# A change to a kernel

A Trainium2 kernel in raw Bass. Each change is traced through the code before it is run; then its result is given, and at the end why.

## The inputs

From the reference program:

~~~python
D_MODEL = 2048
BATCH = 1
SEQ = 256
DEPTH = 1
DEC_BATCH = 8
DEC_SEQ = 4
PAST_LEN = 2048
PAGE_SIZE = 128
N_META = 16
D_CONV = D_MODEL
CONV_W = 3
GLA_HEADS = 4
GLA_DK = D_MODEL // 2 // GLA_HEADS
GLA_DV = D_MODEL // GLA_HEADS
GLA_HK = GLA_HEADS * GLA_DK
GLA_HV = GLA_HEADS * GLA_DV
GATE_RANK = 16
GATE_NORM = 16.0
CHUNK = 64
D_FF = 4 * D_MODEL
ALPHA = (2 * DEPTH) ** 0.25
BETA = (8 * DEPTH) ** -0.25
EPS = 1e-5
SPLITS = (D_CONV, D_CONV, D_CONV, GLA_HK, GLA_HK, GLA_HV, GLA_HV, GATE_RANK, D_MODEL, D_MODEL)
D_IN_PROJ = D_CONV * 3 + GLA_HK * 2 + GLA_HV * 2 + GATE_RANK + D_MODEL * 2
kernel_name = 'gated_conv_gla_hybrid_step'
_drawn_inputs = setup_inputs
def setup_inputs(seed: int = 0) -> dict:
    key = jax.random.key(seed)
    ks = jax.random.split(key, 20)
    f32 = jnp.float32
    n = lambda k, shape, s: jax.random.normal(k, shape, f32) * s
    return {
        'x_prompt': n(ks[0], (BATCH, SEQ, D_MODEL), 1.0),
        'x_sample': n(ks[1], (DEC_BATCH, DEC_SEQ, D_MODEL), 1.0),
        'state_conv': n(ks[2], (DEPTH, DEC_BATCH, CONV_W - 1, D_CONV), 1.0),
        'state_gla': n(ks[3], (DEPTH, DEC_BATCH, GLA_HEADS, GLA_DK, GLA_DV), 1.0),
        'meta': n(ks[4], (N_META, D_MODEL), 1.0),
        'ln_in_w': 1.0 + n(ks[5], (D_MODEL,), 0.02),
        'ln_in_b': n(ks[6], (D_MODEL,), 0.02),
        'w_in': n(ks[7], (DEPTH, D_MODEL, D_IN_PROJ), D_MODEL ** -0.5),
        'conv_w': n(ks[8], (DEPTH, CONV_W, D_CONV), CONV_W ** -0.5),
        'w_a2': n(ks[9], (DEPTH, GATE_RANK, GLA_HK), GATE_RANK ** -0.5),
        'b_a2': n(ks[10], (DEPTH, GLA_HK), 0.1),
        'gn_w': 1.0 + n(ks[11], (DEPTH, GLA_DV), 0.02),
        'w_o': n(ks[12], (DEPTH, D_MODEL, D_MODEL), BETA * D_MODEL ** -0.5),
        'ln1_w': 1.0 + n(ks[13], (DEPTH, D_MODEL), 0.02),
        'ln1_b': n(ks[14], (DEPTH, D_MODEL), 0.02),
        'w1': n(ks[15], (DEPTH, D_MODEL, D_FF), D_MODEL ** -0.5),
        'w2': n(ks[16], (DEPTH, D_FF, D_MODEL), BETA * D_FF ** -0.5),
        'ln2_w': 1.0 + n(ks[17], (DEPTH, D_MODEL), 0.02),
        'ln2_b': n(ks[18], (DEPTH, D_MODEL), 0.02),
    }
def setup_inputs(seed=0):
    import zlib
    import numpy as np
    out = dict(_drawn_inputs(seed))
    spreads = {}
    factors = {'gn_w': 8.0, 'ln1_b': 2.674, 'ln2_w': 2.819, 'ln2_b': 2.841}
    for name, (base, spread) in spreads.items():
        noise = np.random.default_rng([zlib.crc32(name.encode()), seed]).standard_normal(out[name].shape)
        drawn = base * np.exp(spread * noise) if base else spread * noise
        out[name] = __import__('jax').numpy.asarray(drawn.astype(out[name].dtype))
    for name, factor in factors.items():
        out[name] = (out[name] * factor).astype(out[name].dtype)
    return out
~~~

## The kernel

This version passes the check below. Parts that the changes do not touch are left out, as marked.

~~~python
from contextlib import ExitStack
import concourse.bass as bass
from concourse import mybir
F32 = mybir.dt.float32
F32R = mybir.dt.float32r
BF16 = mybir.dt.bfloat16
ALU = mybir.AluOpType
ACT = mybir.ActivationFunctionType
AX_X = mybir.AxisListType.X
P = 128
D = 2048
KT = D // P
META, SEQ = 16, 256
NSEQ, DSEQ = 8, 4
DEC = NSEQ * DSEQ
PROMPT = META + SEQ
T = PROMPT + DEC
N = T - META
HEADS, DK, DV = 4, 256, 512
DT = DK // P
RANK = 16
FF = 4 * D
CW = 3
EPS = 1e-5
ALPHA = 2.0 ** 0.25
GW = 512
NB = GW // P
UK = 2
UNITS = KT // UK
SLOTS = 4
# ... lines 31 to 34 left out
TT = 96
NTT = N // TT
# ... lines 37 to 39 left out
WG, WA, WGA, WGB = 5 * D, 6 * D, 6 * D + RANK, 7 * D + RANK
P_INW, P_INB, P_LW, P_LB, P_BA, P_GN, P_CW = 0, 16, 32, 48, 64, 72, 76
P_ALL = P_CW + CW * KT
LEVELS = [1, 2, 4, 8, 16, 32, 64]
USES = [
    ["z0", "lev_a0", "v0", "lev_b0", "o0", "o1", "o0T", "o1T", "tail"],
    ["z1", "lev_a1", "v1", "lev_b1", "s0", "d0", "d1", "d2", "s1", "d3", "d4", "d5", "s2", "d6", "d7"],
# ... lines 47 to 53 stand in the diff
          w_a2, b_a2, gn_w, w_o, ln1_w, ln1_b, w1, w2, ln2_w, ln2_b,
          y_prompt, y_sample, conv_prompt, gla_prompt, conv_sample, gla_sample):
    w_in, w_o, w1, w2 = w_in[0], w_o[0], w1[0], w2[0]
    with ExitStack() as ctx:
        scope = [ctx]
        def sb(name, shape, dt=F32):
            return scope[-1].enter_context(nc.sbuf_tensor(name, shape, dt))
        def sem(name):
            return ctx.enter_context(nc.semaphore(name))
# ... lines 63 to 65 left out
        x_hi = sb("x_hi", [P, KT, T], F32R)
        x_lo = sb("x_lo", [P, KT, T], F32R)
        mix = sb("mix", [P, KT, N])
        ident = sb("ident", [P, P])
        ones = sb("ones", [P, P])
        params = sb("params", [P, P_ALL])
# ... lines 72 to 77 stand in the diff
        stage = sb("stage", [P, NB, N])
        consts = ExitStack()
# ... lines 80 to 82 left out
        segmask = sb("segmask", [P, NSEQ])
        carry = sb("carry", [P, T], BF16)
        a1T = sb("a1T", [RANK, T])
        stT = sb("stT", [P, KT, NSEQ * 2])
        wa2 = sb("wa2", [RANK, HEADS * DK])
        q_dec = sb("q_dec", [P, DT, NSEQ + 2, 48])
        def phase(alloc):
            with ExitStack() as inner:
                scope.append(inner)
                got = alloc()
# ... lines 93 to 102 stand in the diff
                bT=sb("bT", [P, DT, T]), qh=sb("qh", [P, DT, CHUNK]), prod=sb("prod", [P, 4, CHUNK]),
                ktok=sb("ktok", [P, 2, DT, P]), kst=sb("kst", [P, DT, 96], F32R), vst=sb("vst", [P, NB, 96], F32R),
                V=sb("V", [P, NB, T]), F=sb("F", [P, NB, N]), kt2=sb("kt2", [16, DT, P]),
                kstk=sb("kstk", [96, DT, P]), kms=sb("kms", [96, 2, DT, P], F32R), tmpA=sb("tmpA", [P, CHUNK]),
                wa2h=sb("wa2h", [RANK, DK]),
# ... lines 108 to 126 left out
        bank = [ctx.enter_context(nc.psum_tensor(f"bank{n}", [P, 512], F32)) for n in range(NB)]
        gbank = [ctx.enter_context(nc.psum_tensor(f"gbank{n}", [P, 512], F32)) for n in range(4)]
# ... lines 129 to 133 left out
        bank_full = sem("bank_full")
        bank_free = [sem(f"bank_free{n}") for n in range(NB)]
        g_full = [sem(f"g_full{n}") for n in range(4)]
        g_free = [sem(f"g_free{n}") for n in range(4)]
        x_landed = [sem(f"x_landed{i}") for i in range(3)]
        prow_landed = sem("prow_landed")
        st_landed = sem("st_landed")
# ... lines 141 to 158 stand in the diff
        ln_ready = sem("ln_ready")
        b_ready = sem("b_ready")
# ... lines 161 to 185 left out
        s0_stored = [sem(f"s0_stored{s}") for s in range(S0_SLOTS)]
        s0_updated = sem("s0_updated")
        S_final = sem("S_final")
        S_stored = sem("S_stored")
        m_ready = sem("m_ready")
        tail_stored = sem("tail_stored")
# ... lines 192 to 209 left out
        nbias_step = sem("nbias_step")
        nbias_ready = sem("nbias_ready")
# ... lines 212 to 222 stand in the diff
            return BEFORE[k] + len(USES[k]) * h + USES[k].index(use)
# ... lines 224 to 232 stand in the diff
        def w1_group(b, j):
            return FF_G + 2 * NB * b + j
# ... lines 235 to 237 left out
        def alone(engine):
            engine.sem_inc(waits_alone, 1)
# ... lines 240 to 242 left out
        def split_hi(act, g, i, with_k=None):
            s = i % SLOTS
            act.wait_ge(raw_landed[s], landed(g, i))
            if with_k is not None:
                act.wait_ge(k_landed[s], 16 * (2 * with_k + 1 + i // SLOTS))
            if i >= SLOTS:
                act.wait_ge(units_used, (UNITS - 1) * g + i - SLOTS + 1)
            elif not (isinstance(g, int) and g == 0):
                if i < SLOTS - 1:
                    act.wait_ge(units_used, (UNITS - 1) * (g - 1) + i + SLOTS + 1)
                else:
                    act.wait_ge(bank_full, banks_full(g - 1, NB - 1))
            nc.scalar.activation(w_hi[:, s, :, :], raw[:, s, :, :], ACT.Copy).then_inc(hi_ready, 1)
# ... lines 256 to 260 left out
        def dense_group(pe, g, a_hi, a_lo, cols, operand=None, between=None):
            for i in range(UNITS):
# ... lines 263 to 266 left out
                for n in range(NB):
# ... lines 268 to 271 left out
                    for kk in range(UK):
                        kt = UK * i + kk
# ... lines 274 to 291 left out
        def transpose(out, in_, rows):
            return nc.tensor.transpose(out, in_, ident[0:rows, 0:rows])
        def row_transposes(pe, first, g):
            for n in range(NB):
                pe.wait_ge(bank_free[n], bank_frees(g))
# ... lines 297 to 304 left out
        def _(sp):
            sp.dma_start(xrow[0:META, 0, :], meta).then_inc(x_landed[0], 16)
            sp.dma_start(xrow[META:P, 0, :], x_prompt[0, 0:P - META, :]).then_inc(x_landed[0], 16)
# ... lines 308 to 313 stand in the diff
                alone(sp)
                sp.dma_start(raw[:, slot, :, :], src.rearrange("(k p) c -> p k c", p=P))\
# ... lines 316 to 319 left out
            with sp.Fori(0, HEADS) as h:
                for j, first in enumerate([CC, None, WV, CX, CB, WGA, WG, WGB]):
# ... lines 322 to 324 left out
                    for i in range(UNITS):
                        s, rows = i % SLOTS, slice(i * UK * P, (i + 1) * UK * P)
                        sp.wait_ge(lo_ready, UNITS * (HG * h + j) + i + 1)
# ... lines 328 to 338 left out
            for m, (t, c) in enumerate(PIECES):
                if (t, c) == POOL_PIECE:
                    sp.wait_ge(pool_piece_ready, 1)
                else:
                    sp.wait_ge(yb_ready, m + 1)
                a, e = t * TT, (t + 1) * TT
                n_prompt = min(e, SEQ) - a
                sp.dma_start(y_prompt[0, a:a + n_prompt, c], yrow[0:n_prompt, t, c]).then_inc(out_stored, 16)
# ... lines 347 to 349 left out
            sp.wait_ge(out_stored, 16 * 2 * (NTT + 1))
            for s in range(S0_SLOTS):
                sp.wait_ge(s0_stored[s], 1 + 16 * HEADS * len(range(s, NSEQ, S0_SLOTS)))
            sp.wait_ge(S_stored, 1 + 16 * HEADS)
            sp.wait_ge(tail_stored, 1 + 32 * HEADS)
        @block.tensor
        def _(pe):
            pe.wait_ge(ident_ready, 1)
            pe.wait_ge(prow_landed, 16 * 7)
            transpose(gbank[0][:, 0:P_ALL], prow[0:P_ALL, :], P_ALL).then_inc(g_full[0], 1)
            pe.wait_ge(st_landed, 16)
# ... lines 361 to 383 stand in the diff
                    out = gbank[k][0:w, m * w:(m + 1) * w]
# ... lines 385 to 389 left out
            def state_update(h, use, keys, vals):
                for d in range(DT):
                    pe.wait_ge(g_free[1 + d], g_available(h, 1 + d, use))
                    nc.tensor.matmul(gbank[1 + d][:, :], keys[:, d, :], vals, start=True, stop=True)\
                        .then_inc(g_full[1 + d], 1)
            def seq_read(h, i, first=False):
                s = i % S0_SLOTS
                pe.wait_ge(s0_landed[s], 16 * (len(range(s, NSEQ, S0_SLOTS)) * h + i // S0_SLOTS + 1))
# ... lines 398 to 400 left out
            def seq_write(h, i):
                pe.wait_ge(kms_ready, NSEQ * h + i + 1)
# ... lines 403 to 500 left out
            with pe.Fori(1, NB) as j:
                dense_group(pe, WO_G + j, f_hi, f_lo, MIX, mix_part,
                            between=lambda: row_transposes(pe, lambda t: G_END[t] + j - 1, WO_G + j - 1))
            row_transposes(pe, lambda t: G_END[t] + NB - 1, WO_G + NB - 1)
            for m, k in enumerate([3, 0]):
                pe.wait_ge(diag_ready, m + 1)
                pe.wait_ge(g_free[k], G_END[3] + 1 if k == 3 else G_END[0] + NB)
                for t in range(NTT):
                    last = nc.tensor.matmul(gbank[k][:, t * TT:(t + 1) * TT], ones[0:TT, :], diag[0:TT, m, t, :],
                                            start=True, stop=True)
                last.then_inc(g_full[k], 1)
            def up(b):
                with pe.Fori(0, NB) as j:
                    dense_group(pe, w1_group(b, j), x_hi, x_lo, OUT, lambda i: (x1_ready[i % 2], i // 2 + 1))
# ... lines 515 to 523 left out
            with pe.Fori(1, NB) as j:
                dense_group(pe, w2_group(LAST_B, j), f_hi, f_lo, MIX, down_part(LAST_B),
                            between=lambda: row_transposes(pe, lambda t: G_END[t] + used[t] + j - 1,
                                                           w2_group(LAST_B, j - 1)))
            row_transposes(pe, lambda t: G_END[t] + used[t] + NB - 1, END_G)
        @block.scalar
# ... lines 530 to 559 stand in the diff
                    nc.scalar.activation(dst(n), bank[n][:, 0:dst(n).shape[-1]], func,
                                         scale=(scale if n < DT else 1.0)).then_inc(bank_free[n], 1)
            def normalise(h, c, k, use, rows):
                act.wait_ge(g_full[k], g_filled(h, k, use))
                nc.scalar.activation(junk[0:rows, :], gbank[k][0:rows, :], ACT.Square,
                                     accum_out=ss[0:rows, c:c + 1]).then_inc(ss_ready, 1)
                act.wait_ge(rs_ready, 3 * h + c + 1)
                act.wait_ge(g_full[2], g_filled(h, 2, f"s{c}"))
                nc.scalar.activation(vtok[0:rows, c, :], gbank[k][0:rows, :], ACT.Copy,
                                     scale=rs[0:rows, c:c + 1]).then_inc(g_free[k], 1)
            def rows_back(h, k, use, w, skip, at):
                act.wait_ge(g_full[k], g_filled(h, k, use))
# ... lines 572 to 575 left out
            def exp_level(h, lv):
                act.wait_ge(dist_ready, 7 * h + lv + 1)
                nc.scalar.activation(lev[:, lv, :, :], lev[:, lv, :, :], ACT.Exp, scale=1.0 / 16).then_inc(exp_ready, 1)
            def store_state(h, i):
                s = i % S0_SLOTS
                act.wait_ge(g_free[2], g_emptied(h, 2, f"d{i}"))
                act.dma_start(gla_sample[0, i, bass.ds(h, 1), :, :].rearrange("o (d p) v -> p (o d) v", p=P),
                              S0[:, s, :, :]).then_inc(s0_stored[s], 16)
            with act.Fori(0, HEADS) as h:
                for j in range(HG):
                    g = HG * h + j
                    for i in range(SLOTS, UNITS):
# ... lines 588 to 590 left out
                        if j == 3 and i < 7:
                            lv = i - SLOTS
                            act.wait_ge(dist_ready, 7 * h + 4 + lv + 1)
                            nc.scalar.activation(lev[:, lv, :, 0:2 * CHUNK], lev[:, lv, :, 0:2 * CHUNK], ACT.Exp,
                                                 scale=1.0 / 16).then_inc(exp_ready, 1)
# ... lines 596 to 630 left out
                    if j == 0:
                        for d in range(DT):
                            act.wait_ge(g_full[d], g_filled(h, d, f"z{d}"))
                            nc.scalar.activation(lev[:, 2, d, :], gbank[d][:, 0:T], ACT.Identity,
                                                 bias=params[:, bass.ds(P_BA + DT * h + d, 1)]).then_inc(g_free[d], 1)
# ... lines 636 to 688 left out
            for i in range(UNITS):
                act.wait_ge(norm_ready, i + 1)
                for f in range(UK * i, UK * (i + 1)):
                    last = nc.scalar.activation(mix[:, f, :], mix[:, f, :], ACT.Identity,
                                                bias=params[:, P_LB + f:P_LB + f + 1],
                                                scale=params[:, P_LW + f:P_LW + f + 1])
# ... lines 695 to 731 left out
            for i in range(SLOTS, UNITS):
                split_hi(act, END_G, i)
# ... lines 734 to 737 left out
            nc.scalar.activation(yrow[0:TT, t, c], yrow[0:TT, t, c], ACT.Identity,
                                 bias=nbias[0:TT, t:t + 1], scale=rstd[0:TT, t:t + 1]).then_inc(yn_ready, 1)
# ... lines 740 to 745 stand in the diff
                nc.vector.memset(carry[:, c:c + 1], 0.0)
            nc.vector.memset(carry[:, PROMPT:T:DSEQ], 0.0)
            nc.vector.memset(q_dec[:, :, :, :], 0.0).then_inc(const_ready, 1)
            for i, rows in enumerate([P, P, T - 2 * P]):
                dve.wait_ge(x_landed[i], 16 if i == 1 else 32)
                for q in range(4):
                    last = nc.vector.bn_stats(stats_in[0:rows, i, q, :], xrow[0:rows, i, q * 512:(q + 1) * 512])
                last.then_inc(dve_step, 1)
                dve.wait_ge(dve_step, 3 * i + 2)
# ... lines 755 to 781 stand in the diff
                out, b = halves(lev[:, lv % 4, :, :], 0, hi, L), halves(bT, 0, hi, L)
                nb = hi // (2 * L)
                ref = b[:, :, :, L - 1:L].to_broadcast([P, DT, nb, 2 * L])
                nc.vector.tensor_tensor(out, b, ref, ALU.subtract).then_inc(dve_step, 1)
            def negative(lv, hi):
                x = lev[:, lv, :, 0:hi]
                return nc.vector.scalar_tensor_tensor(out=x, in0=x, scalar=-1.0, in1=x, op0=ALU.mult, op1=ALU.min)
            def levels_evac(h, k, use, w, n, msk, first):
                if not first or k > 0:
                    dve.wait_ge(sc1_ready, 5 * h + k + (0 if first else 3))
                dve.wait_ge(g_full[k], g_filled(h, k, use))
# ... lines 793 to 797 left out
                dve.wait_ge(g_free[k], g_emptied(h, k, use))
# ... lines 799 to 804 left out
            def seq_state(h, i):
                s = i % S0_SLOTS
                for d in range(DT):
                    dve.wait_ge(g_full[1 + d], g_filled(h, 1 + d, f"d{i}"))
                    nc.vector.scalar_tensor_tensor(out=S0[:, s, d, :], in0=S0[:, s, d, :],
                                                   scalar=ebl[:, d, 3 + i:4 + i], in1=gbank[1 + d][:, :],
                                                   op0=ALU.mult, op1=ALU.add).then_inc(g_free[1 + d], 1)
            def prompt_state(h, c):
                for d in range(DT):
                    dve.wait_ge(g_full[1 + d], g_filled(h, 1 + d, f"s{c}"))
                    if c == 0:
                        if d == 0:
                            dve.wait_ge(S_stored, 16 * h + 1)
                        nc.vector.tensor_copy(S[:, d, :], gbank[1 + d][:, :]).then_inc(g_free[1 + d], 1)
                    else:
# ... lines 820 to 826 stand in the diff
                def link(ins):
                    ins.then_inc(dve_step, 1)
                    step[0] += 1
                    dve.wait_ge(dve_step, STEP0 + HS * h + step[0])
                for j in range(HG):
                    g = HG * h + j
                    for i in range(SLOTS, UNITS):
                        split_lo(dve, g, i)
                        if j == 1:
# ... lines 836 to 838 left out
                            dve.wait_ge(dve_step, STEP0 + HS * h + step[0])
                            negative(lv, T).then_inc(dist_ready, 1)
                        if j == 3 and i < 7:
# ... lines 842 to 846 left out
                            dve.wait_ge(dve_step, STEP0 + HS * h + step[0])
                            negative(lv - 4, 2 * CHUNK).then_inc(dist_ready, 1)
                        if j == 4 and i == SLOTS:
                            dve.wait_ge(bank_free[NB - 1], bank_frees(g - 1))
# ... lines 851 to 879 left out
                        if j == 6 and i == SLOTS:
                            dve.wait_ge(bank_free[NB - 1], bank_frees(g - 1))
# ... lines 882 to 884 left out
                    for i in range(SLOTS):
                        split_lo(dve, g + 1, i)
                        if j == 1 and i == 0:
# ... lines 888 to 896 left out
                            nc.vector.tensor_tensor(kh[:, :, PROMPT:T].rearrange("p d (c t) -> p d c t", t=DSEQ),
                                                    v[:, :, :, DSEQ - 1:DSEQ].to_broadcast([P, DT, NSEQ, DSEQ]), v,
                                                    ALU.subtract).then_inc(kd_ready, 1)
                    if j == 0:
                        dve.wait_ge(act_step, 3 * h + 3)
                        link(nc.vector.scalar_tensor_tensor(out=lev[:, 2, :, :], in0=lev[:, 2, :, :], scalar=0.0,
                                                            in1=lev[:, 3, :, :], op0=ALU.min, op1=ALU.subtract))
                        for d in range(DT):
                            last = nc.vector.tensor_tensor_scan(bT[:, d, :], carry[:, :], lev[:, 2, d, :],
                                                                0.0, ALU.mult, ALU.add)
# ... lines 907 to 912 stand in the diff
                    if j == 4:
# ... lines 914 to 917 left out
                        link(nc.vector.tensor_tensor(tmpA[0:48, 0:48], gbank[2][0:48, 0:48], mask2[0:48, 4, :], ALU.mult))
# ... lines 919 to 926 left out
                    if j == 7:
                        dve.wait_ge(silu_ready, h + 1)
                        dve.wait_ge(bank_free[NB - 1], bank_frees(g))
# ... lines 930 to 993 left out
            def chain(ins):
                ins.then_inc(dve_step, 1)
                n_link[0] += 1
                dve.wait_ge(dve_step, AFTER + n_link[0])
            def aggregate(n_th, free_count):
                for t in range(NTT):
                    dve.wait_ge(g_free[t], free_count(t))
                    last = nc.vector.bn_aggr(mv[0:TT, t, :], stats[0:TT, t, :, :].rearrange("p q s -> p (q s)"))
                chain(last)
                nc.vector.tensor_scalar(var[0:TT, :], mv[0:TT, :, 1], EPS, None, ALU.add).then_inc(row_stats, 1)
            aggregate(1, lambda t: G_END[t] + NB)
            for t in range(NTT):
# ... lines 1006 to 1012 stand in the diff
            dve.wait_ge(g_full[3], G_END[3] + 1)
            dve.wait_ge(g_full[0], G_END[0] + NB + 1)
            def normalise(i):
                dve.wait_ge(stage_copied, max(UK * i // NB + 1, NB - 1))
                x = mix[:, UK * i:UK * (i + 1), :]
                chain(nc.vector.tensor_tensor(x, x, gbank[3][:, None, 0:N].to_broadcast([P, UK, N]), ALU.subtract))
# ... lines 1019 to 1027 left out
            dve.sem_inc(g_free[0], 1)
            dve.sem_inc(sq2_ready, 1)
            def up(b):
                with dve.Fori(0, NB) as j:
                    g = w1_group(b, j)
                    group_splits(g)
                    dve.wait_ge(bank_free[NB - 1], bank_frees(g))
# ... lines 1035 to 1052 left out
            def last_sum(j):
                for n in range(NB):
                    dve.wait_ge(bank_full, banks_full(w2_group(LAST_B, j), n))
                    nc.vector.tensor_tensor(stage[:, n, :], mix[:, bass.ds(NB * j + n, 1), :], bank[n][:, 0:N],
                                            ALU.add).then_inc(bank_free[n], 1)
# ... lines 1058 to 1078 left out
            row_stats_of(NB - 1, lambda t: full2[t] + NB, NTT * (NB - 1))
            aggregate(2, lambda t: full2[t] + NB)
            dve.wait_ge(lnrow_landed, 32)
            for m, (t, c) in enumerate(DVE_PIECES):
                x = yrow[0:TT, t, c]
# ... lines 1084 to 1099 stand in the diff
                pstep[0] += 1
                pool.wait_ge(pool_seq, pstep[0])
            seq(nc.gpsimd.memset(ident[:, :], 0.0))
# ... lines 1103 to 1109 stand in the diff
            rights = []
            for m, L in enumerate(LEVELS):
# ... lines 1112 to 1114 left out
            seq(last)
            for m, L in enumerate(LEVELS):
                last = nc.gpsimd.affine_select(out=rights[m], in_=rights[m], compare_op=ALU.is_ge, fill=0.0, base=0,
                                               pattern=[[-2 * L, P // (2 * L)], [0, L]], channel_multiplier=1)
            seq(last)
            for m, L in enumerate(LEVELS):
                last = nc.gpsimd.affine_select(out=rights[m], in_=rights[m], compare_op=ALU.is_ge, fill=0.0, base=L - 1,
                                               pattern=[[2 * L, P // (2 * L)], [0, L]], channel_multiplier=-1)
# ... lines 1123 to 1142 stand in the diff
                pool.wait_ge(s0_stored[s], 16 * (per * h + i // S0_SLOTS) + 1)
                pool.dma_start(S0[:, s, :, :], state_gla[0, i, bass.ds(h, 1), :, :]
# ... lines 1145 to 1159 left out
            with pool.Fori(0, HEADS) as h:
# ... lines 1161 to 1166 left out
                nc.gpsimd.tensor_copy(ebl[:, :, 2:11], eb[:, :, PROMPT - 1:T:DSEQ]).then_inc(ebl_ready, 1)
                pool.wait_ge(bank_free[NB - 1], bank_frees(HG * h + 1))
                def decay(lv, hi):
                    L = LEVELS[lv]
# ... lines 1171 to 1186 left out
                for d in range(DT):
                    rows = q_dec[:, d, :, :].rearrange("p a b -> p (a b)")[:, 48 + META:48 + META + NSEQ * 52]
# ... lines 1189 to 1239 left out
            with pool.Fori(0, NB - 1) as j:
                pool.wait_ge(bank_free[NB - 1], bank_frees(WO_G + j))
# ... lines 1242 to 1244 left out
            pool.wait_ge(bank_free[NB - 1], bank_frees(WO_G + NB - 1))
            nc.gpsimd.tensor_copy(mix[:, KT - NB:KT, :], stage[:, :, :]).then_inc(stage_copied, 1)
            for s in range(S0_SLOTS):
                pool.wait_ge(s0_stored[s], 1 + 16 * HEADS * len(range(s, NSEQ, S0_SLOTS)))
            pool.wait_ge(tail_stored, 1 + 32 * HEADS)
            for row, src in ((ln_w_row, ln2_w), (ln_b_row, ln2_b)):
                pool.dma_start(row[0:TT, :], src[0:1, :].to_broadcast([TT, D])).then_inc(lnrow_landed, 16)
            for i in range(1, UNITS, 2):
                split_x1(pool, nc.gpsimd, i)
            for k in range(NB):
# ... lines 1255 to 1257 left out
                nc.gpsimd.tensor_scalar(x, x, ALPHA, None, ALU.mult).then_inc(acc_ready, 1)
            with pool.Fori(0, FB) as b:
                with pool.Fori(0, NB) as j:
# ... lines 1261 to 1263 left out
                    nc.gpsimd.tensor_copy(f_hi[:, f, :], pair[:, 1, :, :]).then_inc(fhi_ready, 1)
                    pool.wait_ge(fhi_ready, HEADS + NB * b + j + 1)
# ... lines 1266 to 1272 stand in the diff
            t, c = POOL_PIECE
            y = yrow[0:TT, t, c]
            pool.wait_ge(lnrow_landed, 32)
            pool.wait_ge(yn_ready, 1)
            nc.gpsimd.tensor_tensor(y, y, ln_w_row[0:TT, c], ALU.mult).then_inc(pool_w, 1)
            pool.wait_ge(pool_w, 1)
            nc.gpsimd.tensor_tensor(y, y, ln_b_row[0:TT, c], ALU.add).then_inc(pool_piece_ready, 1)
# ... lines 1280 to 1298 left out
~~~

## The check

Each version is built for the chip and then run in the instruction-level simulator with its race detector on. The run must end, and the outputs must be finite and agree with the reference within bounds. A version can fail by a data race, a semaphore race, a deadlock, NaN or inf, wrong values, a read of memory that it has not written, or a refusal by the build. The simulator fills memory that was never written with NaN and refuses most reads of bytes that still belong to an earlier tile. The race detector takes semaphore waits and drains, with what follows from them, as order. Queue order serves between TensorE's matmuls and transposes, except in the row-tile case below; on another engine it does not order a compute instruction's write after an earlier compute instruction's read, whatever the distance. It also counts as data races, when nothing orders them, two engines on one PSUM bank and 32-partition quadrant, reads included; two matmuls from different row tiles of one tiling mode into one bank and quadrant; and two Pool instructions in which different Q7 cores both read or both write the same 16 partitions, the cores being counted from each operand's start partition. A wait on an engine's compute instruction covers its earlier compute instructions. Most reads of SBUF or PSUM bytes last written under another tensor's name are refused, padding included.

## Change 1, to the kernel above

~~~diff
--- before.py
+++ after.py
@@ -47,7 +47,10 @@
     ["lev_a2", "v2", "lev_b2", "s0", "d0", "d1", "d2", "s1", "d3", "d4", "d5", "s2", "d6", "d7"],
     ["kT", "vst", "kst", "o2", "o2T"],
 ]
-BEFORE = [1, 1, 1, 0]
+BEFORE = [7, 6, 5, 1]
+X_BANKS = 3
+X_FIRST = [1, 1, 0]
+HF_SLOTS = 4
 S0_SLOTS = 3
 PIECE_SEQS = {5: [0, 1, 2], 6: [3, 4, 5], 7: [6, 7]}
 def build(nc, x_prompt, x_sample, state_conv, state_gla, meta, ln_in_w, ln_in_b, w_in, conv_w,
@@ -72,6 +75,7 @@
         stats = sb("stats", [P, NTT, KT // NB, 6])
         mv = sb("mv", [P, NTT, 2])
         var = sb("var", [P, NTT])
+        neg_mean = sb("neg_mean", [P, NTT])
         rstd = sb("rstd", [P, NTT])
         nbias = sb("nbias", [P, NTT])
         minus_half = sb("minus_half", [P, NTT])
@@ -93,10 +97,10 @@
                 scope.pop()
             return got
         def start_buffers():
-            return (sb("xrow", [P, 3, D]), sb("wa1", [P, KT, P]), sb("wa1_hi", [P, KT, P], F32R),
-                    sb("wa1_lo", [P, KT, P], F32R), sb("hf", [P, 2, T]), sb("prow", [P, P]), sb("strow", [16, D]),
-                    sb("stats_in", [P, 3, 4, 6]), sb("seg0", [P, NSEQ]))
-        xrow, wa1, wa1_hi, wa1_lo, hf, prow, strow, stats_in, seg0 = phase(start_buffers)
+            return (sb("xrow", [P, 3, D]), sb("wa1", [P, KT, P]), sb("wa1_hi", [P, KT, RANK], F32R),
+                    sb("wa1_lo", [P, KT, RANK], F32R), sb("hf", [P, HF_SLOTS, T]), sb("prow", [P, P]), sb("strow", [16, D]),
+                    sb("stats_in", [P, 3, 4, 6]))
+        xrow, wa1, wa1_hi, wa1_lo, hf, prow, strow, stats_in = phase(start_buffers)
         def head_buffers():
             return dict(
                 lev=sb("lev", [P, 4, DT, T]), eb=sb("eb", [P, DT, T]), kh=sb("kh", [P, DT, T]),
@@ -141,18 +145,18 @@
         wa_landed = sem("wa_landed")
         wa1_landed = sem("wa1_landed")
         row_stats = sem("row_stats")
-        row_sqrt = sem("row_sqrt")
+        row_pow = sem("row_pow")
         row_scale = sem("row_scale")
         row_done = sem("row_done")
+        last_rows_done = sem("last_rows_done")
         const_ready = sem("const_ready")
         ident_ready = sem("ident_ready")
-        hf_ready = sem("hf_ready")
         x_hi_ready = sem("x_hi_ready")
-        x_lo_ready = sem("x_lo_ready")
+        x_lo_ready = [sem("x_lo_ready_even"), sem("x_lo_ready_odd")]
         wa1_split = sem("wa1_split")
         pool_seq = sem("pool_seq")
         pool_head = sem("pool_head")
-        pool_step = sem("pool_step")
+        masks_ready = sem("masks_ready")
         dve_step = sem("dve_step")
         act_step = sem("act_step")
         z_ready = sem("z_ready")
@@ -212,11 +216,10 @@
         pool_w = sem("pool_w")
         pool_piece_ready = sem("pool_piece_ready")
         waits_alone = sem("waits_alone")
-        X_BANKS = KT
         def banks_full(g, n):
-            return X_BANKS + NB * g + n + 1
+            return NB * g + n + 1
         def bank_frees(g):
-            return X_BANKS // NB + g + 1
+            return g + 2
         def landed(g, i):
             return 16 * (2 * g + 1 + i // SLOTS)
         def g_index(h, k, use):
@@ -224,9 +227,9 @@
         def g_filled(h, k, use):
             return g_index(h, k, use) + 1
         def g_emptied(h, k, use):
-            return g_index(h, k, use) + 1 + (k == 3)
+            return g_index(h, k, use) + 1
         def g_available(h, k, use):
-            return g_index(h, k, use) + (k == 3)
+            return g_index(h, k, use)
         G_END = [BEFORE[k] + len(USES[k]) * HEADS for k in range(4)]
         WO_G, FF_G = HG * HEADS, HG * HEADS + NB
         LAST_B = FB - 1
@@ -308,6 +311,10 @@
             sp.dma_start(xrow[:, 1, :], x_prompt[0, P - META:2 * P - META, :]).then_inc(x_landed[1], 16)
             sp.dma_start(xrow[0:META, 2, :], x_prompt[0, 2 * P - META:SEQ, :]).then_inc(x_landed[2], 16)
             sp.dma_start(xrow[META:META + DEC, 2, :], x_sample.rearrange("a b d -> (a b) d")).then_inc(x_landed[2], 16)
+            for src, at, rows in [(ln_in_w, P_INW, 16), (ln_in_b, P_INB, 16), (ln1_w[0], P_LW, 16), (ln1_b[0], P_LB, 16),
+                                  (b_a2[0], P_BA, 8), (gn_w[0], P_GN, 4)]:
+                sp.dma_start(prow[at:at + rows, :], src.rearrange("(r c) -> r c", c=P)).then_inc(prow_landed, 16)
+            sp.dma_start(prow[P_CW:P_ALL, :], conv_w[0].rearrange("w (r c) -> (w r) c", c=P)).then_inc(prow_landed, 16)
             sp.dma_start(wa1[:, :, :], w_in[:, WA:WA + P].rearrange("(k p) c -> p k c", p=P)).then_inc(wa1_landed, 16)
             def load_unit(u, slot, src):
                 sp.wait_ge(lo_ready, u + 1)
@@ -361,23 +368,26 @@
             for k in range(KT):
                 last = transpose(gbank[1][:, 16 * k:16 * k + 16], strow[:, k * P:(k + 1) * P], 16)
             last.then_inc(g_full[1], 1)
-            for k in range(KT):
-                n = k % NB
-                if k >= NB:
-                    pe.wait_ge(bank_free[n], k // NB)
-                for i, rows in enumerate([P, P, T - 2 * P]):
-                    if k == 0:
-                        pe.wait_ge(row_done, i + 1)
-                    last = transpose(bank[n][:, i * P:i * P + rows], xrow[0:rows, i, k * P:(k + 1) * P], rows)
-                last.then_inc(bank_full, 1)
-            pe.wait_ge(wa1_split, 2)
-            for k in range(KT):
-                pe.wait_ge(x_lo_ready, k + 1)
-                out = gbank[2][:, 0:T]
-                nc.tensor.matmul(out, wa1_hi[:, k, :], x_hi[:, k, :], start=(k == 0), stop=False)
-                nc.tensor.matmul(out, wa1_hi[:, k, :], x_lo[:, k, :], start=False, stop=False)
-                last = nc.tensor.matmul(out, wa1_lo[:, k, :], x_hi[:, k, :], start=False, stop=(k == KT - 1))
-            last.then_inc(g_full[2], 1)
+            for k in range(KT + HF_SLOTS):
+                if k < KT:
+                    n = k % X_BANKS
+                    if X_FIRST[n] + k // X_BANKS > 0:
+                        pe.wait_ge(g_free[n], X_FIRST[n] + k // X_BANKS)
+                    for i, rows in enumerate([P, P, T - 2 * P]):
+                        if k == 0:
+                            pe.wait_ge(*((row_done, i + 1) if i < 2 else (last_rows_done, 1)))
+                        last = transpose(gbank[n][:, i * P:i * P + rows], xrow[0:rows, i, k * P:(k + 1) * P], rows)
+                    last.then_inc(g_full[n], 1)
+                if k >= HF_SLOTS:
+                    kt = k - HF_SLOTS
+                    if kt == 0:
+                        pe.wait_ge(wa1_split, 2)
+                    pe.wait_ge(x_lo_ready[kt % 2], kt // 2 + 1)
+                    out = gbank[3][0:RANK, 0:T]
+                    nc.tensor.matmul(out, wa1_hi[:, kt, :], x_hi[:, kt, :], start=(kt == 0), stop=False)
+                    nc.tensor.matmul(out, wa1_hi[:, kt, :], x_lo[:, kt, :], start=False, stop=False)
+                    last = nc.tensor.matmul(out, wa1_lo[:, kt, :], x_hi[:, kt, :], start=False, stop=(kt == KT - 1))
+            last.then_inc(g_full[3], 1)
             def level(h, k, c, c0, w, entries, use):
                 pe.wait_ge(g_free[k], g_available(h, k, use))
                 for m, buf in enumerate(entries):
@@ -530,30 +540,31 @@
         def _(act):
             act.dma_start(wa2[:, :], w_a2[0]).then_inc(wa_landed, 16)
             act.dma_start(strow[:, :], state_conv[0].rearrange("a b d -> (a b) d")).then_inc(st_landed, 16)
-            for i in range(SLOTS):
-                split_hi(act, 0, i)
-            act.wait_ge(wa1_landed, 16)
-            nc.scalar.activation(wa1_hi[:, :, :], wa1[:, :, :], ACT.Copy).then_inc(wa1_split, 1)
-            for i, rows in enumerate([P, P, T - 2 * P]):
-                act.wait_ge(row_stats, i + 1)
-                nc.scalar.activation(rstd[0:rows, i:i + 1], rstd[0:rows, i:i + 1], ACT.Sqrt).then_inc(row_sqrt, 1)
+            def normalise_rows(i):
                 act.wait_ge(row_scale, i + 1)
-                nc.scalar.activation(xrow[0:rows, i, :], xrow[0:rows, i, :], ACT.Identity,
-                                     bias=nbias[0:rows, i:i + 1], scale=rstd[0:rows, i:i + 1]).then_inc(row_done, 1)
+                nc.scalar.activation(xrow[:, i, :], xrow[:, i, :], ACT.Identity, bias=nbias[:, i:i + 1],
+                                     scale=rstd[:, i:i + 1]).then_inc(row_done, 1)
+            normalise_rows(0)
             act.wait_ge(g_full[0], 1)
             nc.scalar.activation(params[:, :], gbank[0][:, 0:P_ALL], ACT.Copy).then_inc(g_free[0], 1)
+            normalise_rows(1)
             act.wait_ge(g_full[1], 1)
             nc.scalar.activation(stT[:, :, :], gbank[1][:, 0:16 * KT], ACT.Copy).then_inc(g_free[1], 1)
+            act.wait_ge(wa1_landed, 16)
+            nc.scalar.activation(wa1_hi[:, :, :], wa1[:, :, 0:RANK], ACT.Copy).then_inc(wa1_split, 1)
             act.wait_ge(g_free[0], 1)
             for k in range(KT):
-                act.wait_ge(bank_full, k + 1)
-                if k >= 2:
-                    act.wait_ge(x_lo_ready, k - 1)
-                nc.scalar.activation(hf[:, k % 2, :], bank[k % NB][:, 0:T], ACT.Identity,
+                n = k % X_BANKS
+                act.wait_ge(g_full[n], X_FIRST[n] + k // X_BANKS + 1)
+                if k >= HF_SLOTS:
+                    act.wait_ge(x_lo_ready[k % 2], (k - HF_SLOTS) // 2 + 1)
+                nc.scalar.activation(hf[:, k % HF_SLOTS, :], gbank[n][:, 0:T], ACT.Identity,
                                      bias=params[:, P_INB + k:P_INB + k + 1],
-                                     scale=params[:, P_INW + k:P_INW + k + 1]).then_inc(bank_free[k % NB], 1)
-            act.wait_ge(g_full[2], 1)
-            nc.scalar.activation(a1T[:, :], gbank[2][0:RANK, 0:T], ACT.Copy).then_inc(g_free[2], 1)
+                                     scale=params[:, P_INW + k:P_INW + k + 1]).then_inc(g_free[n], 1)
+                if k % NB == NB - 1:
+                    split_hi(act, 0, k // NB)
+            act.wait_ge(g_full[3], 1)
+            nc.scalar.activation(a1T[:, :], gbank[3][0:RANK, 0:T], ACT.Copy).then_inc(g_free[3], 1)
             def evacuate(g, dst, func, scale=1.0):
                 for n in range(NB):
                     act.wait_ge(bank_full, banks_full(g, n))
@@ -740,6 +751,8 @@
         @block.vector
         def _(dve):
             dve.sem_inc(lo_ready, SLOTS)
+            for n in range(NB):
+                dve.sem_inc(bank_free[n], 1)
             nc.vector.memset(carry[:, :], 1.0).then_inc(dve_step, 1)
             dve.wait_ge(dve_step, 1)
             for c in (0, CHUNK, 2 * CHUNK):
@@ -755,27 +768,28 @@
                 nc.vector.bn_aggr(mv[0:rows, i, :], stats_in[0:rows, i, :, :].rearrange("p q s -> p (q s)"))\
                     .then_inc(dve_step, 1)
                 dve.wait_ge(dve_step, 3 * i + 3)
-                nc.vector.tensor_scalar(rstd[0:rows, i:i + 1], mv[0:rows, i, 1:2], EPS, None, ALU.add)\
+                nc.vector.tensor_scalar(var[0:rows, i:i + 1], mv[0:rows, i, 1:2], EPS, None, ALU.add)
+                nc.vector.tensor_scalar(neg_mean[0:rows, i:i + 1], mv[0:rows, i, 0:1], -1.0, None, ALU.mult)\
                     .then_inc(row_stats, 1)
-                dve.wait_ge(row_sqrt, i + 1)
-                nc.vector.reciprocal(rstd[0:rows, i:i + 1], rstd[0:rows, i:i + 1]).then_inc(dve_step, 1)
-                dve.wait_ge(dve_step, 3 * i + 4)
-                nc.vector.scalar_tensor_tensor(out=nbias[0:rows, i:i + 1], in0=mv[0:rows, i, 0:1], scalar=-1.0,
-                                               in1=rstd[0:rows, i:i + 1], op0=ALU.mult, op1=ALU.mult)\
-                    .then_inc(row_scale, 1)
+            dve.wait_ge(row_pow, 3)
+            x, i = xrow[0:T - 2 * P, 2, :], 2
+            nc.vector.tensor_scalar(x, x, mv[0:T - 2 * P, i, 0:1], rstd[0:T - 2 * P, i:i + 1], ALU.subtract, ALU.mult)\
+                .then_inc(last_rows_done, 1)
+            for k in range(KT):
+                n = k % X_BANKS
+                dve.wait_ge(g_free[n], X_FIRST[n] + k // X_BANKS + 1)
+                nc.vector.tensor_copy(x_hi[:, k, :], hf[:, k % HF_SLOTS, :]).then_inc(x_hi_ready, 1)
+                if k % 2 == 0:
+                    dve.wait_ge(x_hi_ready, k + 1)
+                    nc.vector.tensor_tensor(x_lo[:, k, :], hf[:, k % HF_SLOTS, :], x_hi[:, k, :].bitcast(F32),
+                                            ALU.subtract).then_inc(x_lo_ready[0], 1)
+                if k == 0:
+                    dve.wait_ge(wa1_split, 1)
+                    nc.vector.tensor_tensor(wa1_lo[:, :, :], wa1[:, :, 0:RANK], wa1_hi[:, :, :].bitcast(F32),
+                                            ALU.subtract).then_inc(wa1_split, 1)
             for i in range(SLOTS):
                 split_lo(dve, 0, i)
-            dve.wait_ge(wa1_split, 1)
-            nc.vector.tensor_tensor(wa1_lo[:, :, :], wa1[:, :, :], wa1_hi[:, :, :].bitcast(F32), ALU.subtract)\
-                .then_inc(wa1_split, 1)
-            dve.wait_ge(pool_step, 1)
-            for q in range(3):
-                nc.vector.tensor_copy(segmask[32 * q:32 * q + 32, :], seg0[0:32, :])
-            for k in range(KT):
-                dve.wait_ge(bank_free[k % NB], k // NB + 1)
-                nc.vector.tensor_copy(x_hi[:, k, :], hf[:, k % 2, :]).then_inc(x_hi_ready, 1)
-            dve.wait_ge(g_free[2], 1)
-            dve.sem_inc(g_free[3], 1)
+            dve.wait_ge(g_free[3], 1)
             def halves(ap, lo, hi, L):
                 return ap[:, :, lo:hi].rearrange("p d (b l) -> p d b l", l=2 * L)
             def distance(h, lv, L, hi):
@@ -820,7 +834,7 @@
                         nc.vector.scalar_tensor_tensor(out=S[:, d, :], in0=S[:, d, :], scalar=ebl[:, d, c:c + 1],
                                                        in1=gbank[1 + d][:, :], op0=ALU.mult, op1=ALU.add)\
                             .then_inc(g_free[1 + d], 1)
-            STEP0 = 10
+            STEP0 = 7
             HS = 7 + 2 * NB + 4
             with dve.Fori(0, HEADS) as h:
                 step = [0]
@@ -907,6 +921,7 @@
                         last.then_inc(b_ready, 1)
                         dve.wait_ge(b_ready, h + 1)
                     if j == 2:
+                        dve.wait_ge(masks_ready, 1)
                         for c in range(2):
                             levels_evac(h, c, f"lev_a{c}", CHUNK, 4, mask[:, 0:4, :], True)
                         levels_evac(h, 2, "lev_a2", 48, 4, mask2[0:48, 0:4, :], True)
@@ -1006,7 +1021,7 @@
                 last = nc.vector.tensor_scalar(diag[0:TT, 0, t, :], ident[0:TT, 0:TT], mv[0:TT, t, 0:1], None, ALU.mult)
             last.then_inc(diag_ready, 1)
             split_lo(dve, FF_G, SLOTS - 1)
-            dve.wait_ge(row_scale, 4)
+            dve.wait_ge(row_scale, 3)
             for t in range(NTT):
                 last = nc.vector.tensor_scalar(diag[0:TT, 1, t, :], ident[0:TT, 0:TT], rstd[0:TT, t:t + 1], None, ALU.mult)
             last.then_inc(diag_ready, 1)
@@ -1084,16 +1099,12 @@
                 nc.vector.scalar_tensor_tensor(out=x, in0=x, scalar=mv[0:TT, t, 0:1], in1=ln_w_row[0:TT, c],
                                                op0=ALU.subtract, op1=ALU.mult).then_inc(yw_ready, 1)
                 if m == 0:
-                    dve.wait_ge(row_scale, 5)
+                    dve.wait_ge(row_scale, 4)
                 dve.wait_ge(yw_ready, m + 1)
                 nc.vector.scalar_tensor_tensor(out=x, in0=x, scalar=rstd[0:TT, t:t + 1], in1=ln_b_row[0:TT, c],
                                                op0=ALU.mult, op1=ALU.add).then_inc(yb_ready, 1)
         @block.gpsimd
         def _(pool):
-            for src, at, rows in [(ln_in_w, P_INW, 16), (ln_in_b, P_INB, 16), (ln1_w[0], P_LW, 16), (ln1_b[0], P_LB, 16),
-                                  (b_a2[0], P_BA, 8), (gn_w[0], P_GN, 4)]:
-                pool.dma_start(prow[at:at + rows, :], src.rearrange("(r c) -> r c", c=P)).then_inc(prow_landed, 16)
-            pool.dma_start(prow[P_CW:P_ALL, :], conv_w[0].rearrange("w (r c) -> (w r) c", c=P)).then_inc(prow_landed, 16)
             pstep = [0]
             def seq(ins):
                 ins.then_inc(pool_seq, 1)
@@ -1103,7 +1114,21 @@
             nc.gpsimd.affine_select(out=ident[:, :], in_=ident[:, :], compare_op=ALU.not_equal, fill=1.0, base=0,
                                     pattern=[[-1, P]], channel_multiplier=1).then_inc(ident_ready, 1)
             nc.gpsimd.memset(ones[:, :], 1.0)
-            nc.gpsimd.memset(minus_half[:, :], -0.5)
+            seq(nc.gpsimd.memset(minus_half[:, :], -0.5))
+            for i, rows in enumerate([P, P, T - 2 * P]):
+                pool.wait_ge(row_stats, i + 1)
+                nc.gpsimd.tensor_tensor(rstd[0:rows, i:i + 1], var[0:rows, i:i + 1], minus_half[0:rows, 0:1], ALU.pow)\
+                    .then_inc(row_pow, 1)
+                if i < 2:
+                    pool.wait_ge(row_pow, i + 1)
+                    nc.gpsimd.tensor_tensor(nbias[0:rows, i:i + 1], neg_mean[0:rows, i:i + 1], rstd[0:rows, i:i + 1],
+                                            ALU.mult).then_inc(row_scale, 1)
+            for started in (*s0_stored, S_stored, tail_stored):
+                pool.sem_inc(started, 1)
+            for k in range(1, KT, 2):
+                pool.wait_ge(x_hi_ready, k + 1)
+                nc.gpsimd.tensor_tensor(x_lo[:, k, :], hf[:, k % HF_SLOTS, :], x_hi[:, k, :].bitcast(F32), ALU.subtract)\
+                    .then_inc(x_lo_ready[1], 1)
             seq(nc.gpsimd.memset(mask[:, :, :], 0.0))
             nc.gpsimd.affine_select(out=mask[:, 0, :], in_=mask[:, 0, :], compare_op=ALU.not_equal, fill=1.0, base=0,
                                     pattern=[[-1, P]], channel_multiplier=1)
@@ -1123,20 +1148,19 @@
             seq(last)
             seq(nc.gpsimd.tensor_copy(mask2[0:48, :, :], mask[0:48, 0:5, 0:48]))
             nc.gpsimd.memset(mask2[0:48, 3:5, META:48], 0.0)
-            seq(nc.gpsimd.memset(seg0[0:32, :], 1.0))
-            seq(nc.gpsimd.affine_select(out=seg0[0:32, :], in_=seg0[0:32, :], compare_op=ALU.is_ge, fill=0.0, base=0,
-                                        pattern=[[-DSEQ, NSEQ]], channel_multiplier=1))
-            nc.gpsimd.affine_select(out=seg0[0:32, :], in_=seg0[0:32, :], compare_op=ALU.is_ge, fill=0.0, base=DSEQ - 1,
-                                    pattern=[[DSEQ, NSEQ]], channel_multiplier=-1).then_inc(pool_step, 1)
-            for started in (*s0_stored, S_stored, tail_stored):
-                pool.sem_inc(started, 1)
-            for k in range(KT):
-                pool.wait_ge(x_hi_ready, k + 1)
-                nc.gpsimd.tensor_tensor(x_lo[:, k, :], hf[:, k % 2, :], x_hi[:, k, :].bitcast(F32), ALU.subtract)\
-                    .then_inc(x_lo_ready, 1)
+            groups = [segmask[32 * q:32 * q + 32, :] for q in range(3)]
+            seq(nc.gpsimd.memset(segmask[:, :], 1.0))
+            for rows in groups:
+                last = nc.gpsimd.affine_select(out=rows, in_=rows, compare_op=ALU.is_ge, fill=0.0, base=0,
+                                               pattern=[[-DSEQ, NSEQ]], channel_multiplier=1)
+            seq(last)
+            for rows in groups:
+                last = nc.gpsimd.affine_select(out=rows, in_=rows, compare_op=ALU.is_ge, fill=0.0, base=DSEQ - 1,
+                                               pattern=[[DSEQ, NSEQ]], channel_multiplier=-1)
+            last.then_inc(masks_ready, 1)
             pool.wait_ge(wa_landed, 16)
             pool.wait_ge(const_ready, 1)
-            pool.wait_ge(g_free[2], 1)
+            pool.wait_ge(g_free[3], 1)
             def load_state(h, i):
                 s = i % S0_SLOTS
                 per = len(range(s, NSEQ, S0_SLOTS))
@@ -1266,7 +1290,7 @@
                     nc.gpsimd.tensor_tensor(f_lo[:, f, :], pair[:, 1, :, :], f_hi[:, f, :].bitcast(F32), ALU.subtract)\
                         .then_inc(f_ready, 1)
             inverse_deviation(5)
-            pool.wait_ge(row_scale, 5)
+            pool.wait_ge(row_scale, 4)
             nc.gpsimd.tensor_tensor(nbias[0:TT, :], mv[0:TT, :, 0], rstd[0:TT, :], ALU.mult).then_inc(nbias_step, 1)
             pool.wait_ge(nbias_step, 1)
             nc.gpsimd.tensor_scalar(nbias[0:TT, :], nbias[0:TT, :], -1.0, None, ALU.mult).then_inc(nbias_ready, 1)
~~~

### Trace

1. The hunks in order, without judgement.
- `BEFORE` becomes `[7, 6, 5, 1]` and `X_BANKS` becomes 3, where it was `KT`; `X_FIRST` and `HF_SLOTS` are new.
- `neg_mean` [P, 3] is added. `wa1_hi` and `wa1_lo` narrow to RANK columns, `hf` grows to 4 slots, and `seg0` goes.
- Semaphores: `row_pow`, `last_rows_done`, a two-way `x_lo_ready` and `masks_ready` arrive; `row_sqrt`, `hf_ready` and `pool_step` leave.
- `banks_full`, `bank_frees`, `g_emptied` and `g_available` lose their offsets.
- The `prow` DMAs move from the Pool queue to SP.
- PE: the x transposes use gbank 0 to 2, and the a1 matmuls use gbank 3 with a lag of four.
- ACT: row normalisation for i = 0, 1, `hf` evacuation from gbank, and `split_hi` interleaved.
- DVE: four `bank_free` increments, a new end of the statistics loop, the last row block, half of `x_lo`, and `STEP0 = 7`.
- DVE later: a wait on `masks_ready`; `row_scale` waits drop to 3 and 4.
- Pool: `pow`, `nbias`, odd `x_lo`, masks and segmask built in place.

2. BEFORE: do the counts agree with the fills? gbank 0 gets the params fill plus k = 0, 3, 6, 9, 12, 15, which is 1 + 6 = 7. gbank 1 gets the state fill plus k = 1, 4, 7, 10, 13, which is 6. gbank 2 gets k = 2, 5, 8, 11, 14, which is 5. gbank 3 gets the a1 fill, 1. The list matches. With the a1 evacuation as a real release of gbank 3, dropping `(k == 3)` is consistent.

3. Space: `hf` grows by 2·304·4 = 2432 bytes per partition, while `wa1_hi` and `wa1_lo` lose 2·16·112·4 = 14336. `neg_mean` is 12 bytes of data. The start phase shrinks.

4. Bank semaphores: `bank_frees(g)` was 4 + g + 1 and is now g + 2, so one release per bank must precede group 0. `dve.sem_inc(bank_free[n], 1)` supplies it, and `banks_full` loses its 16 x fills. These counts close.

5. SP: seven `prow` DMAs each add 16, and PE waits for `16 * 7`. Their sources and destinations are unchanged, so the params transpose can start.

6. The DVE statistics loop: how many increments of `dve_step` remain per trip? Before the loop, `nc.vector.memset(carry[:, :], 1.0).then_inc(dve_step, 1)` gives 1. Each trip then has `last.then_inc(dve_step, 1)` after the `bn_stats`, and the `bn_aggr` increment. The old third one sat on `nc.vector.reciprocal(...)`, which the diff removes. The new `tensor_scalar` into `var` increments nothing, and the one into `neg_mean` increments `row_stats`.

So each trip gave three and now gives two. The waits are `dve.wait_ge(dve_step, 3 * i + 2)`, printed outside the hunk, and `dve.wait_ge(dve_step, 3 * i + 3)`, a context line of the hunk. Neither changes.

7. Running the loop with numbers.
- i = 0: `bn_stats` brings 1 to 2 and the wait is for 2, met. `bn_aggr` brings 3 and the wait is for 3, met. `var` and `neg_mean` are written, `row_stats` = 1.
- i = 1: `x_landed[1]` reaches 16, `bn_stats` brings `dve_step` to 4. The wait is for 3·1 + 2 = 5, and the value is 4.
- i = 2 would stand at 6 against a wait for 8, were it reached.

8. Can something else supply the missing increment? In the old code the values were 2, 3, 4 for i = 0 and 5, 6, 7 for i = 1, ending at 1 + 9 = 10, exactly the old `STEP0 = 10`. The new `STEP0 = 7` equals 1 + 2·3. Both totals leave no room for an increment from elsewhere in this stretch. The lines before the loop are printed: the other memsets touch only `const_ready`, and `sem_inc` goes to `lo_ready` and `bank_free`. DVE's later `link` increments lie behind the blocked wait in its own instruction stream. The wait for 5 is therefore never met.

9. What else stops with it? Pool has done `pow` and `nbias` for i = 0 and blocks at `pool.wait_ge(row_stats, 2)`. ACT finishes `normalise_rows(0)` and the params copy, then blocks in `normalise_rows(1)` at `row_scale` ≥ 2. PE transposes k = 0 for the first row block, then waits for `row_done` 2. SP reaches `load_unit` work that needs `lo_ready` beyond SLOTS. Nothing in that set releases DVE.

10. Could another fault come before this stall? The operands that run first are checked here.
- `pow` on Pool reads `var` and `minus_half`, both SBUF, all starting at partition 0. `minus_half` is behind `seq`, and `var` precedes the `neg_mean` instruction whose increment of `row_stats` Pool awaits.
- `nbias` reads `rstd` after `row_pow` ≥ 1, and ACT reads both after `row_scale` ≥ 1, which covers the earlier `pow`.
- ACT rewrites `xrow[:, 0, :]` in place. The earlier reader is `bn_stats`, completed before the `bn_aggr` that precedes `row_stats`, so the rewrite is ordered.
- PE writes gbank 0 again only after `g_free[0]` ≥ 1, posted by the params copy. The transpose of `xrow[0:P, 0, ...]` waits for `row_done` 1.
No fault appears ahead of the wait.

11. The remaining places, briefly.
- The last row block rewrites `xrow` behind `row_pow` 3 and reads `mv` after its `bn_aggr` was awaited; sound if reached.
- `hf` slots: ACT at k ≥ 4 waits for `x_lo_ready[k % 2]` at (k − 4)//2 + 1, the count that `x_lo` of k − 4 gives: k = 4 waits for 1 on even, k = 15 for 6 on odd, which is k = 11. The `x_hi` read precedes that `x_lo`, so it closes.
- `row_scale` loses one early increment, two instead of three, so the later waits for 3 and 4 fit.
- The segmask groups start at 32q, and each step is behind `seq`; `masks_ready` covers the last.

12. Weighing: the one certain fault is the `dve_step` count, short by one on every schedule at i = 1, and no earlier race or illegal operand was found. The forecast is that DVE waits for 5 with the semaphore at 4, the other engines queue up behind it, and the run does not end.

Verdict before the run: it deadlocks (chance of passing: 2 in 100).

### Result

The version deadlocked.

~~~text
DeadlockException: Deadlock detected!
simulate(): machine quiescent with 51 timeline(s) still parked — deadlock:
  core 0 I-1062: parked on SemWait { wait: SyncWait { sync_type: semaphore, id: 134, ant_name: Some("row_done"), wait_mode: sem_ge_imm, wait_value: Some(2), wait_reg: None }, receive_overhead_ns: 29 }
  core 0 I-115: parked on SemWait { wait: SyncWait { sync_type: semaphore, id: 109, ant_name: Some("lo_ready"), wait_mode: sem_ge_reg, wait_value: None, wait_reg: Some("SP_tmp_112") }, receive_overhead_ns: 0 }
  core 0 I-5075: parked on SemWait { wait: SyncWait { sync_type: semaphore, id: 133, ant_name: Some("row_scale"), wait_mode: sem_ge_imm,
~~~

## Trying a fix

Steps 6 to 9 found it: PE's `row_done` 2, SP's `lo_ready` and, before the cut, `row_scale` stall behind DVE's `dve_step` wait. The waits need stride two. Step 2 missed a kindred slip: `G_END[3]` is now 21, `g_free[3]` ends at 21, yet PE awaits `G_END[3] + 1`.

~~~diff
--- before.py
+++ after.py
@@ -515,5 +515,5 @@
             for m, k in enumerate([3, 0]):
                 pe.wait_ge(diag_ready, m + 1)
-                pe.wait_ge(g_free[k], G_END[3] + 1 if k == 3 else G_END[0] + NB)
+                pe.wait_ge(g_free[k], G_END[3] if k == 3 else G_END[0] + NB)
                 for t in range(NTT):
                     last = nc.tensor.matmul(gbank[k][:, t * TT:(t + 1) * TT], ones[0:TT, :], diag[0:TT, m, t, :],
@@ -765,8 +765,8 @@
                     last = nc.vector.bn_stats(stats_in[0:rows, i, q, :], xrow[0:rows, i, q * 512:(q + 1) * 512])
                 last.then_inc(dve_step, 1)
-                dve.wait_ge(dve_step, 3 * i + 2)
+                dve.wait_ge(dve_step, 2 * i + 2)
                 nc.vector.bn_aggr(mv[0:rows, i, :], stats_in[0:rows, i, :, :].rearrange("p q s -> p (q s)"))\
                     .then_inc(dve_step, 1)
-                dve.wait_ge(dve_step, 3 * i + 3)
+                dve.wait_ge(dve_step, 2 * i + 3)
                 nc.vector.tensor_scalar(var[0:rows, i:i + 1], mv[0:rows, i, 1:2], EPS, None, ALU.add)
                 nc.vector.tensor_scalar(neg_mean[0:rows, i:i + 1], mv[0:rows, i, 0:1], -1.0, None, ALU.mult)\
~~~

The waits become 2, 3, then 4, 5, then 6, 7, which the two increments per trip give, ending at `STEP0 = 7`. PE's later wait becomes 21, the a1 release plus 20 head releases; DVE's `g_full[3]` wait for 22 still fits the extra fill. The main risk is an order hidden in left-out lines, such as readers of `segmask` or buffers that reuse the start phase. A pass is likelier than not. Chance of passing: 80 in 100.

The patched version passed the check.

The run confirms the three edited waits together, in the simulator alone, as the patched version was not run on a chip. The `dve_step` hunk cures the stall, adds no wait and takes back no part of the change. The `g_free[3]` hunk was not tested alone, so the run does not prove it needed. That `g_free[3]` "ends at 21", with "20 head releases", rests partly on left-out lines. The printed lines show no other place to mend.

## Why change 1 failed

The rule comes from the code: a semaphore wait ends only if enough increments can reach it. Before the change, the third `dve_step` increment of each statistics trip, on `nc.vector.reciprocal(...)`, kept the waits spaced by three reachable.

The same rule governs the later wait on `g_free[3]`. There DVE's early `dve.sem_inc(g_free[3], 1)` supplied the one that `G_END[3] + 1` added. The change replaces it by the a1 release, which `BEFORE[3]` now counts, so the added one likely has no release left. No run reached that wait in the failing version.

A chip would hang too: the Trainium skill's page on debugging hangs names unsatisfiable semaphore waits as a cause.

The trace in hindsight. The forecast was right. Steps 6 to 8 decided it, and the repair bears them out.

Step 12's "the one certain fault" is likely too narrow. Step 2 settled `BEFORE` and the helpers but did not follow `G_END[3]` to the PE wait. With `BEFORE[3]` = 1 it is 1 + 5·4 = 21, and the wait became 22; in the earlier kernel it was 21, against 20 head releases plus DVE's `sem_inc`. The patched version waits for `G_END[3]`. The head releases of that bank lie partly in left-out lines.

The pass of the patched version bears out what steps 3, 4, 10 and 11 found sound, as far as the check reaches.

To carry over. When an edit removes an instruction that increments a shared step semaphore, recount each wait on that semaphore, per trip in a loop and after it; when a starting count such as `BEFORE` changes, follow it to each wait whose count is built from it, own offsets included.
